# Prefetch of the next projection's first weight tiles: number of tiles split early, and their staging addresses before the second PEER layer

A Trainium2 kernel in Tile, reviewed for correctness before it was run.

## The reference

~~~python
import math
import jax, jax.numpy as jnp
from jax import lax
import numpy as np
D_MODEL = 1024
BATCH = 1
SEQ = 256
DEPTH = 2
CHUNK = 64
Q_BLOCK = 128
N_A_LAYERS = DEPTH // 2
N_B_LAYERS = DEPTH - N_A_LAYERS
DIFF_HEADS = 8
DIFF_HEAD_DIM = D_MODEL // (2 * DIFF_HEADS)
DIFF_V_DIM = 2 * DIFF_HEAD_DIM
SB_HEADS = 16
SB_HEAD_DIM = D_MODEL // SB_HEADS
PEER_HEADS = 8
PEER_N_KEYS = 128
PEER_N_EXPERTS = PEER_N_KEYS * PEER_N_KEYS
PEER_TOPK = 16
PEER_QUERY_DIM = 128
PEER_HALF = PEER_QUERY_DIM // 2
PEER_TOKEN_BLOCK = 128
ROPE_THETA = 10000.0
LN_EPS = 1e-5
RMS_EPS = 1e-5
DEEPNORM_ALPHA = (2.0 * DEPTH) ** 0.25
DEEPNORM_BETA = (8.0 * DEPTH) ** -0.25
kernel_name = "yoco_diffattn_stickbreak_peer_deepnorm"
def _layer_norm(x, g, b):
    xf = x.astype(jnp.float32)
    mu = jnp.mean(xf, axis=-1, keepdims=True)
    var = jnp.mean(jnp.square(xf - mu), axis=-1, keepdims=True)
    y = (xf - mu) * lax.rsqrt(var + LN_EPS)
    return (y * g.astype(jnp.float32) + b.astype(jnp.float32)).astype(x.dtype)
def _rope_tables(seq):
    pos = jnp.arange(seq, dtype=jnp.float32)
    inv = ROPE_THETA ** (-jnp.arange(0, DIFF_HEAD_DIM, 2, dtype=jnp.float32) / DIFF_HEAD_DIM)
    ang = pos[:, None] * inv[None, :]
    ang = jnp.concatenate([ang, ang], axis=-1)
    return jnp.cos(ang), jnp.sin(ang)
def _rope(t, cos, sin):
    half = t.shape[-1] // 2
    rot = jnp.concatenate([-t[..., half:], t[..., :half]], axis=-1)
    return (t * cos[None, :, None, :] + rot * sin[None, :, None, :]).astype(t.dtype)
def _diff_attention(x, w_qkv, w_o, lam_params, subln_g, lambda_init, cos, sin):
    B, S, D = x.shape
    nb = S // Q_BLOCK
    qkv = x @ w_qkv
    q, k, v = qkv[..., :D], qkv[..., D:2 * D], qkv[..., 2 * D:]
    q = _rope(q.reshape(B, S, 2 * DIFF_HEADS, DIFF_HEAD_DIM), cos, sin)
    k = _rope(k.reshape(B, S, 2 * DIFF_HEADS, DIFF_HEAD_DIM), cos, sin)
    v = v.reshape(B, S, DIFF_HEADS, DIFF_V_DIM)
    kh = k.reshape(B, S, DIFF_HEADS, 2, DIFF_HEAD_DIM).transpose(0, 2, 3, 1, 4)
    vh = v.transpose(0, 2, 1, 3)
    qb = q.reshape(B, nb, Q_BLOCK, DIFF_HEADS, 2, DIFF_HEAD_DIM).transpose(1, 0, 3, 4, 2, 5)
    lp = lam_params.astype(jnp.float32)
    lam = jnp.exp(jnp.sum(lp[0] * lp[1])) - jnp.exp(jnp.sum(lp[2] * lp[3])) + lambda_init
    key_chunk = jnp.arange(S) // CHUNK
    scale = DIFF_HEAD_DIM ** -0.5
    def block(args):
        qblk, i = args
        t = i * Q_BLOCK + jnp.arange(Q_BLOCK)
        mask = key_chunk[None, :] <= (t // CHUNK)[:, None]
        s = jnp.einsum('bhmqd,bhmkd->bhmqk', qblk, kh).astype(jnp.float32) * scale
        p = jax.nn.softmax(jnp.where(mask, s, -jnp.inf), axis=-1)
        a = p[:, :, 0] - lam * p[:, :, 1]
        return jnp.einsum('bhqk,bhkd->bhqd', a.astype(vh.dtype), vh)
    o = lax.map(block, (qb, jnp.arange(nb)))
    of = o.astype(jnp.float32)
    of = of * lax.rsqrt(jnp.mean(of * of, axis=-1, keepdims=True) + RMS_EPS)
    of = of * subln_g.astype(jnp.float32) * (1.0 - lambda_init)
    o = of.astype(x.dtype).transpose(1, 0, 3, 2, 4).reshape(B, S, DIFF_HEADS * DIFF_V_DIM)
    return o @ w_o
def _shared_kv(x, w_kv):
    B, S, D = x.shape
    kv = x @ w_kv
    k = kv[..., :D].reshape(B, S, SB_HEADS, SB_HEAD_DIM).transpose(0, 2, 1, 3)
    v = kv[..., D:].reshape(B, S, SB_HEADS, SB_HEAD_DIM).transpose(0, 2, 1, 3)
    return k, v
def _stick_breaking(x, w_q, w_o, k_sb, v_sb):
    B, S, D = x.shape
    nb = S // Q_BLOCK
    q = (x @ w_q).reshape(B, nb, Q_BLOCK, SB_HEADS, SB_HEAD_DIM).transpose(1, 0, 3, 2, 4)
    key_pos = jnp.arange(S)
    scale = SB_HEAD_DIM ** -0.5
    def block(args):
        qblk, i = args
        t = i * Q_BLOCK + jnp.arange(Q_BLOCK)
        mask = key_pos[None, :] < t[:, None]
        z = jnp.einsum('bhqd,bhkd->bhqk', qblk, k_sb).astype(jnp.float32) * scale
        log_one_minus = jnp.where(mask, jax.nn.log_sigmoid(-z), 0.0)
        tail = lax.cumsum(log_one_minus, axis=3, reverse=True) - log_one_minus
        a = jnp.where(mask, jnp.exp(jax.nn.log_sigmoid(z) + tail), 0.0)
        return jnp.einsum('bhqk,bhkd->bhqd', a.astype(v_sb.dtype), v_sb)
    o = lax.map(block, (q, jnp.arange(nb)))
    o = o.transpose(1, 0, 3, 2, 4).reshape(B, S, SB_HEADS * SB_HEAD_DIM)
    return o @ w_o
def _peer(x, w_pq, sub_keys, u, v):
    B, S, D = x.shape
    T = B * S
    xt = x.reshape(T, D)
    q = (xt @ w_pq).reshape(T, PEER_HEADS, 2, PEER_HALF)
    scores = jnp.einsum('thcd,hckd->thck', q, sub_keys).astype(jnp.float32)
    s_top, i_top = lax.top_k(scores, PEER_TOPK)
    cand = s_top[:, :, 0, :, None] + s_top[:, :, 1, None, :]
    cand_ids = i_top[:, :, 0, :, None] * PEER_N_KEYS + i_top[:, :, 1, None, :]
    g_s, g_i = lax.top_k(cand.reshape(T, PEER_HEADS, PEER_TOPK * PEER_TOPK), PEER_TOPK)
    expert_ids = jnp.take_along_axis(cand_ids.reshape(T, PEER_HEADS, PEER_TOPK * PEER_TOPK), g_i, axis=-1)
    gates = jax.nn.softmax(g_s, axis=-1).astype(x.dtype)
    nblk = T // PEER_TOKEN_BLOCK
    n_sel = PEER_HEADS * PEER_TOPK
    ids_b = expert_ids.reshape(nblk, PEER_TOKEN_BLOCK, n_sel)
    g_b = gates.reshape(nblk, PEER_TOKEN_BLOCK, n_sel)
    x_b = xt.reshape(nblk, PEER_TOKEN_BLOCK, D)
    def block(args):
        xblk, idb, gb = args
        u_sel = jnp.take(u, idb, axis=0)
        h = jax.nn.gelu(jnp.einsum('td,ted->te', xblk, u_sel), approximate=False)
        v_sel = jnp.take(v, idb, axis=0)
        return jnp.einsum('te,ted->td', gb * h, v_sel)
    out = lax.map(block, (x_b, ids_b, g_b))
    return out.reshape(B, S, D)
def setup_inputs(seed: int = 0) -> dict:
    key = jax.random.key(seed)
    ks = jax.random.split(key, 16)
    D = D_MODEL
    f32 = jnp.float32
    nrm = lambda k, shape, s: jax.random.normal(k, shape, f32) * s
    v_col_scale = jnp.concatenate([jnp.ones((2 * D,), f32), jnp.full((D,), DEEPNORM_BETA, f32)])
    kv_col_scale = jnp.concatenate([jnp.ones((D,), f32), jnp.full((D,), DEEPNORM_BETA, f32)])
    return {
        "x": nrm(ks[0], (BATCH, SEQ, D), 1.0),
        "ln_g": 1.0 + nrm(ks[1], (DEPTH, 2, D), 0.02),
        "ln_b": nrm(ks[2], (DEPTH, 2, D), 0.02),
        "w_qkv_a": nrm(ks[3], (N_A_LAYERS, D, 3 * D), D ** -0.5) * v_col_scale,
        "w_o_a": nrm(ks[4], (N_A_LAYERS, DIFF_HEADS * DIFF_V_DIM, D), D ** -0.5 * DEEPNORM_BETA),
        "lambda_qk_a": nrm(ks[5], (N_A_LAYERS, 4, DIFF_HEAD_DIM), 0.1),
        "subln_g_a": 1.0 + nrm(ks[6], (N_A_LAYERS, DIFF_V_DIM), 0.02),
        "w_kv_b": nrm(ks[7], (D, 2 * D), D ** -0.5) * kv_col_scale,
        "w_q_b": nrm(ks[8], (N_B_LAYERS, D, SB_HEADS * SB_HEAD_DIM), D ** -0.5),
        "w_o_b": nrm(ks[9], (N_B_LAYERS, SB_HEADS * SB_HEAD_DIM, D), D ** -0.5 * DEEPNORM_BETA),
        "peer_w_q": nrm(ks[10], (DEPTH, D, PEER_HEADS * PEER_QUERY_DIM), D ** -0.5),
        "peer_sub_keys": nrm(ks[11], (DEPTH, PEER_HEADS, 2, PEER_N_KEYS, PEER_HALF), PEER_HALF ** -0.5),
        "peer_u": nrm(ks[12], (DEPTH, PEER_N_EXPERTS, D), D ** -0.5),
        "peer_v": nrm(ks[13], (DEPTH, PEER_N_EXPERTS, D), DEEPNORM_BETA * PEER_HEADS ** -0.5),
    }
def reference(x, ln_g, ln_b, w_qkv_a, w_o_a, lambda_qk_a, subln_g_a, w_kv_b, w_q_b, w_o_b,
              peer_w_q, peer_sub_keys, peer_u, peer_v):
    S = x.shape[1]
    cos, sin = _rope_tables(S)
    k_sb = None
    v_sb = None
    for layer in range(DEPTH):
        if layer < N_A_LAYERS:
            lambda_init = 0.8 - 0.6 * math.exp(-0.3 * layer)
            mix = _diff_attention(x, w_qkv_a[layer], w_o_a[layer], lambda_qk_a[layer],
                                  subln_g_a[layer], lambda_init, cos, sin)
        else:
            if layer == N_A_LAYERS:
                k_sb, v_sb = _shared_kv(x, w_kv_b)
            j = layer - N_A_LAYERS
            mix = _stick_breaking(x, w_q_b[j], w_o_b[j], k_sb, v_sb)
        x = _layer_norm(DEEPNORM_ALPHA * x + mix, ln_g[layer, 0], ln_b[layer, 0])
        ffn = _peer(x, peer_w_q[layer], peer_sub_keys[layer], peer_u[layer], peer_v[layer])
        x = _layer_norm(DEEPNORM_ALPHA * x + ffn, ln_g[layer, 1], ln_b[layer, 1])
    return x
_drawn_inputs = setup_inputs
def setup_inputs(seed=0):
    import zlib
    import numpy as np
    out = dict(_drawn_inputs(seed))
    spreads = {}
    factors = {'subln_g_a': 5.905}
    for name, (base, spread) in spreads.items():
        noise = np.random.default_rng([zlib.crc32(name.encode()), seed]).standard_normal(out[name].shape)
        drawn = base * np.exp(spread * noise) if base else spread * noise
        out[name] = __import__('jax').numpy.asarray(drawn.astype(out[name].dtype))
    for name, factor in factors.items():
        out[name] = (out[name] * factor).astype(out[name].dtype)
    return out
~~~

## The kernel before

This version gave wrong values:

~~~text
output 0 (1, 256, 1024): relative error 8.657e-02 (under 2e-2 is asked for); farthest at (0, 221, 974): 0.637657642364502 for 0.08708986639976501
~~~

Parts that the change does not touch are left out, as marked.

~~~python
import math
from contextlib import ExitStack
import numpy as np
import concourse.bass as bass
import concourse.tile as tile
from concourse import mybir
from concourse._compat import with_exitstack
F32 = mybir.dt.float32
F32R = mybir.dt.float32r
BF16 = mybir.dt.bfloat16
F16 = mybir.dt.float16
U32 = mybir.dt.uint32
I32 = mybir.dt.int32
AF = mybir.ActivationFunctionType
OP = mybir.AluOpType
AX = mybir.AxisListType
P = 128
D = 1024
T = 256
NB = 2
DC = 8
HA = 8
HB = 16
HP = 8
K = 16
NE = 128
ALPHA = 4.0 ** 0.25
LAMBDA0 = 0.2
BIG = 1.0e30
EPS = 1e-5
GS = 2.0 ** 14
OH = 7
SPANS = []
_o = 0
for _a in range(K):
    SPANS.append((_a, _o, K // (_a + 1)))
    _o += K // (_a + 1)
NCAND = _o
TAIL = 3
AHEAD = 0
N_STORED = 40
RING = 14
N_EXTRA = 2 * RING
O_A = 28672
O_B = 30720
O_G = 26624
O_XF = 24576
@with_exitstack
def trunk(ctx: ExitStack, tc: tile.TileContext, x, xT, ln_g, ln_b, w_qkv, w_o_a, lam_p, subln, w_kv,
          w_q, w_o_b, w_pq, sub_k, uT, v, rope, ln_c, out):
    nc = tc.nc
    const = ctx.enter_context(tc.tile_pool(name="const", bufs=1))
    bigp = ctx.enter_context(tc.tile_pool(name="bigp", bufs=1))
    stg = ctx.enter_context(tc.tile_pool(name="stg", bufs=3))
    work = ctx.enter_context(tc.tile_pool(name="work", bufs=2))
    psum = ctx.enter_context(tc.tile_pool(name="psum", bufs=4, space=bass.MemoryType.PSUM))
    big = bigp.tile([P, NE * T], F32, name="big")
    def reg(off, *shape):
        n = int(np.prod(shape))
        a = big[:, off:off + n]
        if len(shape) == 2:
            return a.rearrange("p (a b) -> p a b", b=shape[1])
        if len(shape) == 3:
            return a.rearrange("p (a b c) -> p a b c", b=shape[1], c=shape[2])
        if len(shape) == 4:
            return a.rearrange("p (a b c d) -> p a b c d", b=shape[1], c=shape[2], d=shape[3])
        return a
    jp = const.tile([P, P], I32, name="jp")
    nc.gpsimd.iota(jp, pattern=[[1, P]], base=0, channel_multiplier=-1)
    ident = const.tile([P, P], F32, name="ident")
    nc.vector.tensor_scalar(ident, jp, 0.0, None, OP.is_equal)
    identb = const.tile([P, P], BF16, name="identb")
    nc.vector.tensor_scalar(identb, jp, 0.0, None, OP.is_equal)
    ntri = const.tile([P, P], F32, name="ntri")
    nc.vector.tensor_scalar(ntri, jp, 0.0, -1.0, OP.is_le, OP.mult)
    nones = const.tile([P, P], F32, name="nones")
    nc.vector.memset(nones, -1.0)
    cmask = const.tile([P, P], BF16, name="cmask")
    nc.vector.tensor_scalar(cmask, jp, 0.0, -BIG, OP.is_le, OP.mult)
    bmask = const.tile([P, 64], BF16, name="bmask")
    nc.vector.memset(bmask, 0.0)
    nc.vector.memset(bmask[:64], -BIG)
    iota = const.tile([P, P], F32, name="iota")
    nc.gpsimd.iota(iota, pattern=[[1, P]], base=0, channel_multiplier=0, allow_small_or_imprecise_dtypes=True)
    iota4 = const.tile([P, P, 4], F16, name="iota4")
    nc.vector.tensor_copy(iota4, iota.unsqueeze(2).to_broadcast([P, P, 4]))
    mhalf = const.tile([P, 8], F32, name="mhalf")
    nc.vector.memset(mhalf, -0.5)
    rp = reg(O_XF, NB, 4, 64)
    sg = const.tile([P, 1], F32, name="sg")
    lnc = const.tile([P, 2, 2, 2, DC], F32, name="lnc")
    lam4 = reg(O_XF + 512, 4, 64)
    nlam = const.tile([P, 1], F32, name="nlam")
    def bcast(ap, n):
        return bass.AP(tensor=ap.tensor, offset=ap.offset, ap=[[0, P], [1, n]])
    def queue_after(a, b):
        tc.add_manual_dep(a.ins, b.ins.name,
                          mybir.DependencyInfo(mybir.DependencyClass.NoSync, mybir.DependencyReason.DATA),
                          reason="order on the engine")
    class Units:
        def __init__(self):
            self.n = 0
            self.hold = None
        def get(self, src, eng, k=1, after=None):
            raw = stg.tile([P, D], F32, name="raw")
            self.dma = nc.sync.dma_start(raw if k == 1 else raw.rearrange("p (k n) -> p k n", k=k), src)
            return self.split(raw, eng, after)
        def split(self, raw, eng, after=None):
            h = stg.tile([P, D], F32R, name="h")
            l = stg.tile([P, D], F32R, name="l")
            self.h = nc.scalar.activation(h, raw, AF.Copy)
            e = nc.vector if eng == "v" else nc.gpsimd
            if eng == "a":
                self.n += 1
                e = nc.vector if self.n % 2 else nc.gpsimd
            o = e.tensor_tensor(l, raw, h.bitcast(F32), OP.subtract)
            if after:
                queue_after(self.h, after[0])
                queue_after(o, after[1])
            return h, l
        def prefetch(self, src, raws):
            self.raws = [reg(o, D) for o in raws]
            self.pre = []
            for d, raw in enumerate(self.raws):
                self.later(raw, src(d))
            for d in range(AHEAD):
                h = [work.tile([P, 512], F32R, name="ahead", tag="hw", bufs=RING) for _ in range(2)]
                for f in range(2):
                    queue_after(nc.scalar.activation(h[f], self.raws[d][:, f * 512:(f + 1) * 512], AF.Copy), self.h)
                self.pre.append([h])
                if d == 0:
                    self.low(d)
        def low(self, d, after=None):
            l = [work.tile([P, 512], F32R, name="ahead", tag="hw", bufs=RING) for _ in range(2)]
            h, = self.pre[d]
            self.pre[d].append(l)
            for f in range(2):
                o = nc.gpsimd.tensor_tensor(l[f], self.raws[d][:, f * 512:(f + 1) * 512], h[f].bitcast(F32), OP.subtract)
                if after:
                    queue_after(o, after)
        def after(self, d):
            return [self.xhl[i][min(d + 1, DC - 1)] for i in range(2)]
        def prefetched(self):
            for d in range(1, AHEAD):
                self.low(d, self.hold)
            return self.pre + [self.split(raw, "v", self.after(AHEAD + i)) for i, raw in enumerate(self.raws[AHEAD:])]
        def later(self, dst, src):
            queue_after(nc.sync.dma_start(dst, src), self.dma)
    units = Units()
    def xtiles():
        return (work.tile([P, DC, T], F32R, name="xh", bufs=1), work.tile([P, DC, T], F32R, name="xl", bufs=1))
    def accs(tag):
        a = [[psum.tile([P, 512], F32, name=tag, tag=tag) for _ in range(NB)] for _ in range(2)]
        return [[a[f][b] for f in range(2)] for b in range(NB)]
    def passes(acc, b, f, xh, xl, d, h, l, first, last):
        ts, fs = slice(b * P, (b + 1) * P), slice(f * 512, (f + 1) * 512)
        for q, (a, w) in enumerate(((xh, h), (xh, l), (xl, h))):
            nc.tensor.matmul(acc[b][f], a[:, d, ts], w[:, fs], start=(first and q == 0), stop=(last and q == 2))
    def tail_passes(acc, held):
        if not held:
            return
        with tc.manual_schedule(engines={mybir.EngineType.PE}):
            for args in held:
                for f in range(2):
                    passes(acc, 0, f, *args)
            for f in range(2):
                for args in held:
                    passes(acc, 1, f, *args)
    def moving_steps(acc, xh, xl, src, eng="a", tail=0, ahead=None):
        held = []
        for d in range(DC):
            h, l = units.get(src(d), "v" if d >= DC - tail else eng)
            if d >= DC - tail:
                held.append((d, h, l))
            else:
                for b in range(NB):
                    for f in range(2):
                        passes(acc, b, f, xh, xl, d, h, l, d == 0, d == DC - 1)
            yield
        if ahead:
            units.prefetch(*ahead)
        tail_passes(acc, [(xh, xl, d, h, l, d == 0, d == DC - 1) for d, h, l in held])
    def moving(xh, xl, src, tag, eng="a"):
        acc = accs(tag)
        for _ in moving_steps(acc, xh, xl, src, eng):
            pass
        return acc
    def stationary(xh, xl, src, tag, first=False):
        acc = [psum.tile([P, 2, T], F32, name=tag, tag=tag) for _ in range(4)]
        pre = units.prefetched() if first else []
        for d in range(DC):
            hl = pre[d] if d < len(pre) else units.get(src(d), "v" if first else "a", 1, units.after(d) if first else None)
            seq = [(n, q) for n in range(8) for q in range(2)] + [(n, 2) for n in range(8)]
            if first and d == 0:
                seq = [(n, q) for q in range(3) for n in range(8)]
            for n, q in seq:
                w, a = hl[q // 2], (xh, xl, xh)[q]
                w, c = (w[n // 4], n % 4 * P) if isinstance(w, list) else (w, n * P)
                nc.tensor.matmul(acc[n // 2][:, n % 2, :], w[:, c:c + P], a[:, d, :],
                                 start=(d == 0 and q == 0 and n % 2 == 0),
                                 stop=(d == DC - 1 and q == 2), skip_group_check=True)
        return acc
    def pq_src(layer):
        return lambda d: w_pq[layer, d * P:(d + 1) * P, :]
    def k_src(d):
        return w_kv[d * P:(d + 1) * P, 0:D]
    def load_gb(layer, s):
        g, bb = reg(O_G, D), reg(O_G + D, D)
        units.later(g, bcast(ln_g[layer, s], D))
        units.later(bb, bcast(ln_b[layer, s], D))
        return g, bb
    class Residual:
        def __init__(self, acc, res, y):
            self.acc, self.res, self.y = acc, res, y
            self.st = [work.tile([P, 2, 6], F32, name="st") for _ in range(NB)]
            self.mv = [work.tile([P, 4], F32, name="mv") for _ in range(NB)]
            self.nmr = work.tile([P, 1], F32, name="nmr")
        def add(self, b, c0, c1):
            y, f = self.y, c0 // 512
            a = self.acc[b][f][:, c0 - f * 512:c1 - f * 512]
# ... lines 221 to 249 left out
    def layer_norm(acc, res, y, layer, s, gb, xh, xl):
        xf = reg(O_XF, DC, T)
        pts = [psum.tile([P, 2, T], F32, name="w", tag="w") for _ in range(4)]
# ... lines 253 to 305 left out
    def diff_attention(xh, xl):
        W = w_qkv[0]
        Q, KK, V = reg(0, NB, D), reg(2048, NB, D), reg(4096, NB, D)
        TMP = reg(6144, NB, D)
        QT, KT = reg(8192, DC, T), reg(10240, DC, T)
# ... lines 311 to 322 left out
        def tr(srcv, dstT, tag):
            for b in range(NB):
                for g in range(2):
                    pt = psum.tile([P, 4, P], F32, name=tag, tag=tag)
# ... lines 327 to 353 left out
        def v_steps(av):
            for i in range(8):
                f = i // 4
                h, l = units.get(v_src(i), "a", 2)
                for k in range(2):
                    d = 2 * (i % 4) + k
                    for b in range(NB):
                        ts = slice(b * P, (b + 1) * P)
                        for q, (a, w) in enumerate(((xh, h), (xh, l), (xl, h))):
                            nc.tensor.matmul(av[b][f], a[:, d, ts], w[:, k * 512:(k + 1) * 512],
                                             start=(d == 0 and q == 0), stop=(d == DC - 1 and q == 2))
                if i % 4 == 3:
                    for b in range(NB):
                        nc.scalar.activation(V[:, b, f * 512:(f + 1) * 512], av[b][f], AF.Copy)
                yield
        def pview(i, b):
            nk = P * (b + 1)
            return pbuf[i][:, b * 512:b * 512 + 4 * nk].rearrange("p (m h k) -> p m h k", h=2, k=nk)
        def s1(i):
            hs = slice(2 * i, 2 * i + 2)
            for b in (1, 0):
                nk = P * (b + 1)
                p = pview(i, b)
                for m in range(2):
                    ps = psum.tile([P, 2, nk], F32, name="w", tag="w")
                    ms = slice(m * 64, (m + 1) * 64)
                    for j in range(2):
                        o = ps[:, j, :]
                        h = 2 * i + j
                        nc.tensor.matmul(o, QT[ms, h, b * P:(b + 1) * P], KT[ms, h, 0:nk], start=True, stop=False)
                        nc.tensor.matmul(o[:, nk - 64:nk], identb, bmask, start=False, stop=True)
                    nc.vector.tensor_reduce(stats[:, 0, m, b, hs], ps, axis=AX.X, op=OP.max, negate=True)
                    for j in range(2):
                        h = 2 * i + j
                        nc.scalar.activation(p[:, m, j, :], ps[:, j, :], AF.Exp, bias=stats[:, 0, m, b, h:h + 1],
                                             scale=1.0, accum_out=stats[:, 1, m, b, h:h + 1])
            nc.vector.reciprocal(stats[:, 2, :, :, hs], stats[:, 1, :, :, hs])
            nc.vector.scalar_tensor_tensor(stats[:, 3, 0, :, hs], stats[:, 1, 0, :, hs], nlam,
                                           stats[:, 2, 1, :, hs], OP.mult, OP.mult)
            for b in range(NB):
                p = pview(i, b)
                for j in range(2):
                    h = 2 * i + j
                    nc.vector.scalar_tensor_tensor(p[:, 0, j, :], p[:, 1, j, :], stats[:, 3, 0, b, h:h + 1],
                                                   p[:, 0, j, :], OP.mult, OP.add)
        def s2(i):
            p0, p1 = pview(i, 0), pview(i, 1)
            a = aT[i % 2]
            srcs = [p1[:, 0, j, kb * P:(kb + 1) * P] for j in range(2) for kb in range(2)]
            srcs += [p0[:, 0, j, :] for j in range(2)]
            for c0, c1 in ((0, 4), (4, 6)):
                pt = psum.tile([P, c1 - c0, P], F32, name="w", tag="w")
                for c in range(c0, c1):
                    nc.tensor.transpose(pt[:, c - c0, :], srcs[c], ident)
                nc.scalar.activation(a[:, c0:c1, :], pt, AF.Copy)
        om = {}
        def s3(i):
            a = aT[i % 2]
            hs = slice(2 * i, 2 * i + 2)
            ps = psum.tile([P, 2, NB, P], F32, name="om", tag="acc" if i < 2 else "w")
            for j in range(2):
                vs = slice((2 * i + j) * P, (2 * i + j + 1) * P)
                nc.tensor.matmul(ps[:, j, 0, :], a[:, 4 + j, :], V[:, 0, vs], start=True, stop=True)
                for kb in range(2):
                    nc.tensor.matmul(ps[:, j, 1, :], a[:, 2 * j + kb, :], V[:, kb, vs], start=(kb == 0),
                                     stop=(kb == 1))
            ov, sq = osb[:, hs], osq[:, hs]
            def st(k):
                return stats[:, k, 0, :, hs]
            def sth(k):
                return st(k).rearrange("p b h -> p h b")
            nc.scalar.activation(sq, ps, AF.Square)
            nc.vector.tensor_tensor(st(3), st(2), st(2), OP.mult)
            nc.vector.tensor_reduce(sth(4), sq, axis=AX.X, op=OP.add)
            nc.vector.tensor_tensor(st(5), st(4), st(3), OP.mult)
            nc.vector.tensor_scalar(st(6), st(5), 1.0 / P, EPS, OP.mult, OP.add)
            nc.gpsimd.tensor_tensor(st(7), st(6), mhalf[:, 0:4].rearrange("p (a b) -> p a b", b=2), OP.pow)
            nc.vector.tensor_tensor(st(5), st(7), st(2), OP.mult)
            nc.vector.tensor_tensor(ov, ps, sth(5).unsqueeze(3).to_broadcast([P, 2, NB, P]), OP.mult)
            om[i] = ov
        def s4(i, oh, ol):
            hs = slice(2 * i, 2 * i + 2)
            ov = om.pop(i)
            pt = psum.tile([P, 2, T], F32, name="w", tag="w")
            for j in range(2):
                for b in range(NB):
                    nc.tensor.transpose(pt[:, j, b * P:(b + 1) * P], ov[:, j, b, :], ident)
            nc.scalar.activation(oh[:, hs, :], pt, AF.Copy, scale=sg)
            nc.vector.scalar_tensor_tensor(ol[:, hs, :], pt, sg, oh[:, hs, :].bitcast(F32), OP.mult, OP.subtract)
        av = accs("acc")
        for i, _ in enumerate(v_steps(av)):
            if 1 <= i < 5:
                rope_half(ak, KK, *halves[i - 1], 2)
            if i == 4:
                tr(KK, KT, "w")
                s1(0)
                s1(1)
            if i == 5:
                s1(2)
                s2(0)
                s3(0)
            if i == 6:
                s1(3)
                s2(1)
                s3(1)
        gb = load_gb(0, 0)
        units.later(reg(O_A, NB, D), x)
        oh, ol = xtiles()
        acc = accs("acc")
        wo = moving_steps(acc, oh, ol, lambda d: w_o_a[0, d * P:(d + 1) * P, :], tail=TAIL,
                          ahead=(pq_src(0), range(0, 4096, 1024)))
        for i in range(4):
            if i < 2:
                s2(i + 2)
                s3(i + 2)
            s4(i, oh, ol)
            next(wo)
            next(wo)
        for _ in wo:
            pass
        return acc, gb
    def stick_breaking(xh, xl):
        QT, KT, V = reg(0, DC, T), reg(2048, DC, T), reg(4096, NB, D)
        spb = [reg(6144 + i * 512, 512) for i in range(4)]
        zab = [reg(8192 + i * 512, 512) for i in range(4)]
        ab = [reg(10240 + i * 384, 384) for i in range(HB)]
        ak = stationary(xh, xl, k_src, "acc", True)
        units.natural()
        for n in range(4):
            nc.scalar.activation(KT[:, 2 * n:2 * n + 2, :], ak[n], AF.Copy)
        aq = stationary(xh, xl, lambda d: w_q[0, d * P:(d + 1) * P, :], "w")
        for n in range(4):
            qe = nc.scalar.activation(QT[:, 2 * n:2 * n + 2, :], aq[n], AF.Copy, scale=0.125)
        table = nc.scalar.preload_act_table_set("natural_log_exp_and_others")
        queue_after(table, qe)
        zt = {}
        def s1(h):
            c, r = h // 2, slice((h % 2) * 64, (h % 2) * 64 + 64)
            z = psum.tile([P, 512], F32, name="w", tag="w")
            zt[h] = z
            nc.tensor.matmul(z[:, 0:256], KT[r, c, 0:P], QT[r, c, :], start=True, stop=False, skip_group_check=True)
            nc.tensor.matmul(z[:, 256:384], KT[r, c, P:T], QT[r, c, P:T], start=False, stop=False,
                             skip_group_check=True)
            nc.tensor.matmul(z[:, 0:P], identb, cmask, start=False, stop=False, skip_group_check=True)
            nc.tensor.matmul(z[:, 256:384], identb, cmask, start=False, stop=False, skip_group_check=True)
            za, sp = zab[h % 4][:, :384], spb[h % 4][:, :384]
            queue_after(nc.scalar.activation(za, z[:, :384], AF.Abs), table)
            nc.scalar.activation(za, za, AF.Exp, scale=-1.0)
            nc.scalar.activation(za, za, AF.Ln, bias=1.0)
            nc.vector.scalar_tensor_tensor(sp, z[:, :384], 0.0, za, OP.max, OP.add)
        def s2(h):
            z, sp = zt[h], spb[h % 4]
            nc.tensor.matmul(z[:, 0:256], ntri, sp[:, 0:256], start=False, stop=False, skip_group_check=True)
            nc.tensor.matmul(z[:, 256:384], ntri, sp[:, 256:384], start=False, stop=True, skip_group_check=True)
            nc.tensor.matmul(z[:, P:T], nones, sp[:, 256:384], start=False, stop=True, skip_group_check=True)
            nc.scalar.activation(ab[h], z[:, :384], AF.Exp)
        def s3(c, oh, ol):
            o = psum.tile([P, T], F32, name="w", tag="w")
            for k in range(2):
                h, r = 2 * c + k, slice(k * 64, k * 64 + 64)
                a = ab[h]
                hs = slice(h * 64, h * 64 + 64)
                nc.tensor.matmul(o[r, :], V[:, 0, hs], a[:, 0:256], start=True, stop=False, skip_group_check=True)
                nc.tensor.matmul(o[r, P:T], V[:, 1, hs], a[:, 256:384], start=False, stop=True,
                                 skip_group_check=True)
            nc.scalar.activation(oh[:, c, :], o, AF.Copy)
            nc.vector.tensor_tensor(ol[:, c, :], o, oh[:, c, :].bitcast(F32), OP.subtract)
        for i in range(HB + 2):
            if i < HB:
                s1(i)
            if i >= 2:
                s2(i - 2)
        av = moving(xh, xl, lambda d: w_kv[d * P:(d + 1) * P, D:2 * D], "acc")
        for f in range(2):
            for b in range(NB):
                nc.vector.tensor_copy(V[:, b, f * 512:(f + 1) * 512], av[b][f])
        oh, ol = xtiles()
        acc = accs("acc")
        gb = load_gb(1, 0)
        wo = moving_steps(acc, oh, ol, lambda d: w_o_b[0, d * P:(d + 1) * P, :], tail=TAIL,
                          ahead=(pq_src(1), range(16384, 20480, 1024)))
        for c in range(DC + 1):
            if c < DC:
                s3(c, oh, ol)
            if c >= 1:
                next(wo)
        for _ in wo:
            pass
        return acc, gb
    def peer(layer, xh, xl, spill, o_res):
        subk = reg(18432, HP, NE)
        nc.sync.dma_start(subk, sub_k[layer].rearrange("p (h k) -> p h k", k=NE))
        qp = reg(14336, HP, T)
        aq = stationary(xh, xl, pq_src(layer), "acc", True)
        units.natural()
        spill()
        for n in range(4):
            nc.scalar.activation(qp[:, 2 * n:2 * n + 2, :], aq[n], AF.Copy)
        idxT = work.tile([P, 4, T], F16, name="idxT", bufs=1)
        hx = {}
        def scores(b):
            sc = reg(19456 + b * 2048, 2 * HP, NE)
            for g in range(4):
                ps = psum.tile([P, 4, NE], F32, name="acc", tag="acc")
                c = g % 2
                r = slice(c * 64, c * 64 + 64)
                for j in range(4):
                    h = 4 * (g // 2) + j
                    nc.tensor.matmul(ps[:, j, :], qp[r, h, b * P:(b + 1) * P], subk[r, h, :], start=True, stop=True)
                nc.scalar.activation(sc[:, 8 * (g // 2) + c:8 * (g // 2) + c + 7:2, :], ps, AF.Copy)
            return sc
        def routing(b, sc):
            o = 23552 + b * 4096
            s16 = reg(o, HP, 2, K)
            i16 = reg(o + 256, HP, 2, K)
            i16f = reg(o + 512, HP, 2, K)
            cs = reg(o + 768, HP, NCAND)
            ce = reg(o + 1168, HP, NCAND)
            g16 = reg(o + 1568, HP, K)
            p16 = reg(o + 1696, HP, K)
            p16f = reg(o + 1824, HP, K)
            e16 = reg(o + 1952, HP, K)
            sm = reg(o + 2080, 2, HP)
            eq = [reg(o + 2112 + i * 800, K, NCAND) for i in range(2)]
            s16l = s16.rearrange("p h c k -> p (h c) k")
            i16l = i16.rearrange("p h c k -> p (h c) k").bitcast(U32)
            p16u = p16.bitcast(U32)
            def top16(vals, s, i):
                nc.vector.max(s[:, 0:8], vals)
                nc.vector.max_index(i[:, 0:8], s[:, 0:8], vals)
                nc.vector.match_replace(vals, s[:, 0:8], vals, -3.0e38)
                nc.vector.max(s[:, 8:16], vals)
                nc.vector.max_index(i[:, 8:16], s[:, 8:16], vals)
            for li in range(2 * HP):
                top16(sc[:, li, :], s16l[:, li, :], i16l[:, li, :])
                yield 1.0
            nc.vector.tensor_copy(i16f.rearrange("p h c k -> p (h c k)"), i16.rearrange("p h c k -> p (h c k)").bitcast(U32))
            nc.vector.tensor_scalar(i16f[:, :, 0, :], i16f[:, :, 0, :], float(NE), None, OP.mult)
            for t, c in ((s16, cs), (i16f, ce)):
                for a0, off, n in SPANS[:8]:
                    if a0 in (6, 7):
                        continue
                    if a0 == 5:
                        nc.vector.tensor_tensor(
                            c[:, :, off:off + 6].rearrange("p h (a b) -> p h a b", b=2),
                            t[:, :, 0, 5:8].unsqueeze(3).to_broadcast([P, HP, 3, 2]),
                            t[:, :, 1, 0:2].unsqueeze(2).to_broadcast([P, HP, 3, 2]), OP.add)
                        continue
                    nc.vector.tensor_tensor(c[:, :, off:off + n], t[:, :, 1, 0:n],
                                            t[:, :, 0, a0:a0 + 1].to_broadcast([P, HP, n]), OP.add)
                nc.vector.tensor_tensor(c[:, :, NCAND - 8:NCAND], t[:, :, 0, 8:16],
                                        t[:, :, 1, 0:1].to_broadcast([P, HP, 8]), OP.add)
                yield 1.0
            for h in range(HP):
                top16(cs[:, h, :], g16[:, h, :], p16u[:, h, :])
                if h % 2:
                    yield 1.2
            nc.vector.tensor_copy(p16f.rearrange("p h k -> p (h k)"), p16.rearrange("p h k -> p (h k)").bitcast(U32))
            gm = e16
            for h in range(HP):
                q = eq[h % 2]
                nc.vector.tensor_tensor(q, iota[:, 0:NCAND].unsqueeze(1).to_broadcast([P, K, NCAND]),
                                        p16f[:, h, :].unsqueeze(2).to_broadcast([P, K, NCAND]), OP.is_equal)
                nc.vector.tensor_tensor(q, q, ce[:, h, :].unsqueeze(1).to_broadcast([P, K, NCAND]), OP.mult)
                nc.vector.tensor_reduce(e16[:, h, :], q, axis=AX.X, op=OP.add)
                yield 2.7
            ei = i16.rearrange("p h c k -> p (h c k)").bitcast(I32)
            nc.vector.tensor_copy(ei[:, 0:P], e16.rearrange("p h k -> p (h k)"))
            nc.vector.tensor_scalar(ei[:, P:2 * P], ei[:, 0:P], 127, None, OP.bitwise_and)
            nc.vector.tensor_scalar(ei[:, 0:P], ei[:, 0:P], 7, None, OP.logical_shift_right)
            ef = i16f.rearrange("p h c k -> p (h c k)")
            nc.vector.tensor_copy(ef, ei)
            gx = s16.rearrange("p h c k -> p (h c k)")[:, 0:P].rearrange("p (h k) -> p h k", k=K)
            nc.vector.tensor_tensor(gx, g16, g16[:, :, 0:1].to_broadcast([P, HP, K]), OP.subtract)
            nc.scalar.activation(gx, gx, AF.Exp)
            nc.vector.tensor_reduce(sm[:, 0, :], gx, axis=AX.X, op=OP.add)
            nc.vector.reciprocal(sm[:, 1, :], sm[:, 0, :])
            nc.vector.tensor_tensor(gx, gx, sm[:, 1, :].unsqueeze(2).to_broadcast([P, HP, K]), OP.mult)
            yield 2.0
            pt = psum.tile([P, 3, P], F32, name="acc", tag="acc")
            nc.tensor.transpose(pt[:, 0, :], ef[:, 0:P], ident)
            nc.tensor.transpose(pt[:, 1, :], ef[:, P:2 * P], ident)
            nc.tensor.transpose(pt[:, 2, :], gx.rearrange("p h k -> p (h k)"), ident)
            bs = slice(b * P, (b + 1) * P)
            nc.scalar.activation(idxT[:, 0:2, bs], pt[:, 0:2, :], AF.Copy)
            nc.scalar.activation(idxT[:, 2, bs], pt[:, 2, :], AF.Copy, scale=GS)
            nc.vector.scalar_tensor_tensor(idxT[:, 3, bs], pt[:, 2, :], GS, idxT[:, 2, bs], OP.mult, OP.subtract)
            yield 0.5
        def h_pair(i, eng, dst):
            ps = psum.tile([P, 2, T], F32, name="w", tag="w")
            for k in range(2):
                h, l = units.get(uT[layer, i + k], eng)
                for d in range(DC):
                    ds = slice(d * P, (d + 1) * P)
                    for q, (w, a) in enumerate(((h, xh), (h, xl), (l, xh))):
                        nc.tensor.matmul(ps[:, k, :], w[:, ds], a[:, d, :], start=(d == 0 and q == 0),
                                         stop=(d == DC - 1 and q == 2))
                        yield
            nc.scalar.activation(dst, ps.rearrange("p a b -> p (a b)"), AF.Gelu)
        def slot(i):
            return big[:, i * T:(i + 2) * T]
        sc = [scores(b) for b in range(NB)]
        def route_all():
            for b in range(NB):
                yield from routing(b, sc[b])
        side = route_all()
        credit = 0.0
        for i in range(0, N_STORED, 2):
            for _ in h_pair(i, "p", slot(i)):
                credit += 0.109
                while credit > 0.0:
                    c = next(side, None)
                    if c is None:
                        credit = -1e9
                        break
                    credit -= c
        for _ in side:
            pass
        def extra():
            for i in range(N_STORED, N_STORED + N_EXTRA, 2):
                hx[i] = work.tile([P, 2 * T], F32, name="hx", tag="hw", bufs=RING)
                yield from h_pair(i, "p", hx[i])
        ex = extra()
        nst = N_EXTRA * 24 - 48
        done = 0
        ctx2 = ExitStack()
        ctx2.enter_context(tc.manual_schedule(engines={mybir.EngineType.PE}))
        for t in range(0, T, 4):
            ps = psum.tile([P, 4, NE], F32, name="acc", tag="acc")
            col = [idxT[:, c, t:t + 4].unsqueeze(1).to_broadcast([P, P, 4]) for c in range(4)]
            oa, oj, gh, gl = (work.tile([P, P, 4], F16, name=m, tag="oh", bufs=OH) for m in ("oa", "oj", "gh", "gl"))
            nc.vector.tensor_tensor(oj, iota4, col[1], OP.is_equal)
            nc.vector.tensor_tensor(gh, oj, col[2], OP.mult)
            nc.vector.tensor_tensor(gl, oj, col[3], OP.mult)
            nc.vector.tensor_tensor(oa, iota4, col[0], OP.is_equal)
            for k in range(4):
                nc.tensor.matmul(ps[:, k, :], gh[:, :, k], oa[:, :, k], start=True, stop=False)
                nc.tensor.matmul(ps[:, k, :], gl[:, :, k], oa[:, :, k], start=False, stop=True)
            while done * T < (t + 4) * nst:
                next(ex, None)
                done += 1
            pv = ps.rearrange("p t i -> p i t")
            wv = big.rearrange("p (i t) -> p i t", t=T)[:, :, t:t + 4]
            nc.vector.scalar_tensor_tensor(wv[:, 0:N_STORED], pv[:, 0:N_STORED], 1.0 / GS, wv[:, 0:N_STORED], OP.mult, OP.mult)
            nc.scalar.activation(wv[:, N_STORED:], pv[:, N_STORED:], AF.Copy, scale=1.0 / GS)
        ctx2.close()
        acc = [[psum.tile([P, 512], F32, name="acc", tag="acc") for _ in range(2)] for _ in range(NB)]
        ext = list(range(N_STORED, N_STORED + N_EXTRA, 2))
        fresh = list(range(N_STORED + N_EXTRA, NE, 2))
        stored = list(range(0, N_STORED, 2))
        order = ext + fresh + stored
        fq = list(fresh)
        def make_fresh():
            if fq:
                i = fq.pop(0)
                hx[i] = work.tile([P, 2 * T], F32, name="hx", tag="hw", bufs=RING)
                for _ in h_pair(i, "p", hx[i]):
                    pass
        wq = {}
        todo = list(ext)
        def weigh(n):
# ... lines 715 to 721 left out
        def prep(i):
# ... lines 723 to 725 left out
            wh = work.tile([P, 2 * T], F32R, name="wh", tag="hw", bufs=RING)
            wl = work.tile([P, 2 * T], F32R, name="wl", tag="hw", bufs=RING)
# ... lines 728 to 774 left out
    def late_consts():
# ... lines 776 to 780 left out
        ls = const.tile([P, 2], F32, name="ls")
# ... lines 782 to 811 left out
def kernel(x, ln_g, ln_b, w_qkv_a, w_o_a, lambda_qk_a, subln_g_a, w_kv_b, w_q_b, w_o_b,
# ... lines 813 to 834 left out
    args = [nc.dram_tensor(f"in_{k}", a.shape, mybir.dt.from_np(a.dtype), kind="ExternalInput").ap()
            for k, a in arrays.items()]
    o = nc.dram_tensor("out_0_dram", (T, D), F32, kind="ExternalOutput").ap()
# ... lines 838 to 842 left out
~~~

## The change

While the tail of the output projection runs, the kernel loads the first four row blocks of the next projection into free parts of `big`. With `AHEAD = 3`, three of them get their high float32r halves before the layer norm, in tiles of the `hw` ring, so TensorE can start the query projection as soon as the normalised activations exist. Before the second PEER layer the blocks now sit at 8192, 9216, 16384 and 17408. Those are the dead softplus scratch of stick-breaking attention and the free space below the sub-key table.

~~~diff
--- before.py
+++ after.py
@@ -36,9 +36,9 @@
     SPANS.append((_a, _o, K // (_a + 1)))
     _o += K // (_a + 1)
 NCAND = _o
 TAIL = 3
-AHEAD = 0
+AHEAD = 3
 N_STORED = 40
 RING = 14
 N_EXTRA = 2 * RING
 O_A = 28672
@@ -530,9 +530,9 @@
         oh, ol = xtiles()
         acc = accs("acc")
         gb = load_gb(1, 0)
         wo = moving_steps(acc, oh, ol, lambda d: w_o_b[0, d * P:(d + 1) * P, :], tail=TAIL,
-                          ahead=(pq_src(1), range(16384, 20480, 1024)))
+                          ahead=(pq_src(1), (8192, 9216, 16384, 17408)))
         for c in range(DC + 1):
             if c < DC:
                 s3(c, oh, ol)
             if c >= 1:
~~~

## The check

The check is the build for the chip, then a run in the instruction-level simulator with its race detector on. The run must end, and the outputs must be finite and agree with the reference within bounds. The ways it can end:

A. it passes
B. a data race: two accesses to the same memory (SBUF, PSUM or DRAM) that nothing orders, a PSUM bank conflict among them
C. a semaphore race: a wait that different increments can meet, or an increment or clear that is not ordered with a wait and can change what the wait sees
D. deadlock or hang: instructions wait on each other for ever, whether the build finds the cycle, the simulator stops, or the run times out
E. NaN or inf turns up in an output or on the way
F. wrong values: finite, but they differ from the reference by more than the check allows
G. a read of memory that was never written or still holds another tile's data, or an access out of bounds
H. the build refuses the kernel: no space, an operand or instruction that the hardware rules do not allow, or a check of the builder such as low-precision accumulation
I. the chip stops the program with an error

## The review, before the run

**Staging addresses against `subk`, the largest risk.** `peer` issues `nc.sync.dma_start(subk, ...)` into `reg(18432, HP, NE)`, which is 18432 to 19455. Only afterwards does it call `stationary(..., True)`, whose `units.prefetched()` still reads the raw blocks.

The old offsets were 16384, 17408, 18432 and 19456, so the third block was exactly `subk`. Dependency tracking orders that overwrite faithfully, and the split then takes sub-keys for rows 256 to 383 of `w_pq[1]`. Sub-keys have scale 1/8 against 1/32, so the false block adds query variance of about 2 where the whole true query has about 1. Layer 1 routing is largely lost.

A rough size of the FFN term is 0.11 rms beside `ALPHA * x` at 1.41. A mostly wrong expert choice there gives an error slightly below 0.1, which fits the reported 8.66e-2. An additional fault in layer 0 should give more.

The new blocks cover 8192–10239 and 16384–18431. The last one ends where `subk` starts, so the overlap is gone. `AHEAD = 3` alone would not have cured it: `low(2)` runs in `prefetched()` and still reads `self.raws[2]` after the sub-key load.

**New overlap with attention buffers.** 8192–10239 is exactly the four `zab` buffers. Their last reader is the `scalar_tensor_tensor` in `s1(15)`, long before `units.prefetch` in the output projection. Tile tracks this write-after-read on `big`. `spb` ends at 8191, and `ab` runs from 10240 to 16383, so `s3` is untouched.

**Between load and last read.** The visible layer-norm buffers start at 24576 (`O_XF`, `O_G`, `O_A`, `O_B`). `qp` (14336–16383), `sc` (from 19456) and `slot(i)` are written after the projection in code order. Layer 0 keeps 0–4095, the dead `Q` and `KK`, and these avoid its `subk` as well.

**Slots of `hw`.** `prefetch` takes six high tiles and two low tiles, and `prefetched()` takes four more low tiles. That makes 12 live against `RING = 14`. Their last readers are the matmuls of d = 0 to 2, which need no further `hw` tile. The 14 `hx` tiles of `extra()` come later. Every tile of the tag is 2 KiB per partition, and the tag already existed, so SBUF use does not grow.

**Slots of `stg`.** Only raw block 3 now goes through `split`, so pressure on the three-deep `h` and `l` tags falls.

**Indexing.** `pre` has four entries: three of two lists, one of two tiles. `isinstance(w, list)` selects `w[n // 4]` and column `n % 4 * P`, so eight column groups map onto two 512-wide halves. `after(AHEAD + i)` gives index 4, inside the clamp. The loop continues at d = 4 with `units.get`.

**PSUM.** For d = 0 the order is q-outer. `start` is set only for q = 0 and even n, once per bank, before the odd half writes. Later passes accumulate. This flag logic is unchanged.

**Order and engines.** High copies are queued after `self.h`, ScalarE after ScalarE. Low parts run on GpSimd from SBUF only. Data dependencies remain tracked; the manual edges only add order. `hold` is set in omitted code and may be None, which `low` accepts.

**Numerics.** The early high and low parts use the same copy and subtraction as `split`, and the three passes are the same.

**Least trust.** The call that prefetches `k_src` at the end of the first PEER layer lies in omitted lines. There the eight early `ahead` tiles share the ring with `hx`, `wh` and `wl`. The older `wh` and `wl` tiles are released by matmuls that do not need the new ones, and eight slots still leave six, so a slot cycle looks unlikely. It cannot be closed from the lines shown.

Chances: A 82%, B 3%, C 1%, D 5%, E 1%, F 5%, G 1%, H 2%, I 0%.
Forecast: A.

## The result

The version passed the check.

## Why

The two runs support the main point. The version before failed with finite values at relative error 8.657e-02; the version after, which differs only in `AHEAD` and one tuple of offsets, passed.

**Staging against the sub-keys.** In `peer`, `subk = reg(18432, HP, NE)` covers 8 × 128 = 1024 columns, 18432 to 19455. The load `nc.sync.dma_start(subk, ...)` comes before `stationary(xh, xl, pq_src(layer), "acc", True)`, whose `units.prefetched()` still reads the staged blocks.

The old `range(16384, 20480, 1024)` put block 2 at 18432, the same columns exactly. With `AHEAD = 0` all four blocks were split there, after the sub-key load. Every access was ordered as the code writes it, so no race or stale read appeared. Sub-keys simply stood in for rows 256 to 383 of `w_pq[1]`, and layer 1 routed on bad queries.

The new blocks cover 8192–10239 and 16384–18431. The last ends one column before `subk`.

**What `AHEAD` does by itself.** With three blocks ahead, the high half of block 2 is taken before the layer norm. Its low half is still taken in `prefetched()` by `self.low(d, self.hold)`, after the sub-key load. At the old offset that low half would be sub-keys minus the true high half, so high plus low would come out near the sub-keys again (not run).

**The reused attention scratch.** 8192–10239 is the four `zab` buffers. Their last reader in code order is `nc.vector.scalar_tensor_tensor(sp, z[:, :384], 0.0, za, OP.max, OP.add)` in `s1(15)`. The prefetch comes after all eight steps of the output projection, and the dependency on `big` orders the load behind that read. `spb` ends at 8191 and `ab` starts at 10240.

**Writers after the load.** `qp` (14336–16383) and `sc` (from 19456) miss all four blocks. The stored `slot(i)` tiles (0–10239) cover the two at 8192 and 9216, and the later writes through `wv[:, N_STORED:]` cover the other two. All of these come after the projection in code order, so tracking orders them behind the reads. Layer 0 stages at 0–4095, away from its `subk`, both before and after.

**The `hw` ring.** `prefetch` takes 3 × 2 high tiles and 2 low tiles, and `prefetched()` takes 4 more low tiles: 12 against `RING = 14`. `AHEAD = 4` would ask for 16, so the last low tiles would have to wait for matmuls of the first block (not run).

**Mixed forms of weights.** `pre` holds three entries of half-width lists and one entry of full tiles. `w[n // 4], n % 4 * P` maps eight 128-wide groups onto two 512-wide halves. Dropping the modulo would index beyond the second half (not run).

**Not settled.** No run has only one of the two edits. The prefetch for `k_src`, any setting of `hold`, part of the layer norm and the body of `spill` are in lines left out; the pass shows they work in the simulator, but the shown lines do not say why.

## On a chip

Nothing shown ran on a chip. The Trainium skill's page "ScalarE: Activation LUTs" gives `exp` as measured off by up to 165 ULP over inputs in [1, 2), and the layer 1 queries behind the top-16 choice follow from `exp` and `Ln` results, so a near-tie between experts could fall differently there. How closely the simulator models this is not shown.

## The review in hindsight

The review was right, and the deciding step was to list the old offsets next to `subk`: "so the third block was exactly `subk`". It also noted that the reads in `units.prefetched()` come after the sub-key load in code order, which explained both the wrong values and the absence of a race.

It also held the earlier error of 8.66e-2 against an estimate for layer 1 routing alone. That gave a reason to think no second fault hid in layer 0, though the estimate is rough and no run isolates it.

The count of 12 `hw` tiles against 14 was worked out from the loops. The `k_src` prefetch was named as unclosable from the lines shown, and the pass shows it did no harm in the simulator.

The sentence on `slot(i)` was right, but it left out that those slots overlap the blocks at 8192 and 9216, and that the later `wv` writes reach the other two. Code order and tracking protect the blocks there, not distance.

## What to carry to other kernels

When a prefetch stages data in a hand-partitioned buffer, write down the interval of every region written between the load and its last read, later phases included. Dependency tracking orders an overlapping write in the order of the code, so the result can be finite wrong values with no race reported. When tiles are held early from a shared ring, count those alive at once against `bufs` whenever the depth changes.
